# A change to a kernel

A Trainium2 kernel in Tile. Each change is traced through the code before it is run; then its result is given, and at the end why.

## The inputs

From the reference program:

~~~python
D_MODEL = 1024
BATCH = 1
SEQ = 256
DEPTH = 2
CHUNK = 64
Q_BLOCK = 128
MEM_LEN = 256
A_HEADS = 8
A_HEAD_DIM = 64
A_LEFT_CHUNKS = 8
A_BAND = (A_LEFT_CHUNKS + 1) * CHUNK
A_REL_MIN = -(CHUNK - 1)
A_REL_MAX = 256
A_REL_SIZE = A_REL_MAX - A_REL_MIN + 1
B_HEADS = 8
B_Q_LORA = 384
B_KV_LORA = 256
B_NOPE = 64
B_ROPE = 32
B_V = 64
ROPE_BASE = 10000.0
C_HEADS = 8
C_HEAD_DIM = 64
N_BRANCHES = 3
BRANCH_WIDTH = 512
A_COLS = 3 * A_HEADS * A_HEAD_DIM
B_COLS = B_Q_LORA + B_KV_LORA + B_ROPE
C_COLS = 3 * C_HEADS * C_HEAD_DIM
GATE_COLS = N_BRANCHES * D_MODEL
IN_COLS = A_COLS + B_COLS + C_COLS + C_HEADS + GATE_COLS
XA_HEADS = 4
XA_HEAD_DIM = 128
FFN_HIDDEN = ((8 * D_MODEL // 3 + 255) // 256) * 256
LN_EPS = 1e-5
RMS_EPS = 1e-6
CTX_LEN = 256
GRID_W = 64
A_WIDTH = 512
A_GROUPS = 4
CHUNK_2 = 128
B_QK_DIM = 64
B_V_DIM = 2 * B_QK_DIM
B_WIDTH = B_HEADS * B_V_DIM
QK_COLS = 2 * B_HEADS * B_QK_DIM
ROPE_THETA = 10000.0
C_WIDTH = 512
CONV_W = 3
N_BRANCH = 3
A_U = 0
def setup_inputs(seed=0):
    out = dict(first_inputs(seed))
    for name, value in second_inputs(seed + 1).items():
        if name != "x":
            out[name + "_2"] = value
    return out
def setup_inputs(seed=0):
    import zlib
    import numpy as np
    out = dict(_drawn_inputs(seed))
    spreads = {}
    factors = {'b_gate': 8.0,
     'b_q_norm': 8.0,
     'b_kv_norm': 8.0,
     'norm1_g_2': 4.497,
     'norm2_g_2': 18.791,
     'sgu_ln_g_2': 49.944,
     'sgu_b_2': 49.648,
     'q_norm_g_2': 29.551,
     'k_norm_g_2': 34.774,
     'lam_q1_2': 3.299,
     'lam_k1_2': 200.0,
     'lam_q2_2': 6.346,
     'lam_k2_2': 200.0,
     'subln_g_2': 200.0,
     'ffn_conv_b_2': 20.447}
    for name, (base, spread) in spreads.items():
        noise = np.random.default_rng([zlib.crc32(name.encode()), seed]).standard_normal(out[name].shape)
        drawn = base * np.exp(spread * noise) if base else spread * noise
        out[name] = __import__('jax').numpy.asarray(drawn.astype(out[name].dtype))
    for name, factor in factors.items():
        out[name] = (out[name] * factor).astype(out[name].dtype)
    return out
~~~

## The kernel

This version passes the check below. Parts that the changes do not touch are left out, as marked.

~~~python
import math
from contextlib import ExitStack
import concourse.bass as bass
import concourse.tile as tile
from concourse import mybir
from concourse._compat import with_exitstack
F32 = mybir.dt.float32
F32R = mybir.dt.float32r
I32 = mybir.dt.int32
AF = mybir.ActivationFunctionType
ALU = mybir.AluOpType
AX = mybir.AxisListType
PSUM = bass.MemoryType.PSUM
DRAM = bass.MemoryType.DRAM
L = 2
D = 1024
# ... lines 17 to 22 left out
def body(ctx: ExitStack, tc: tile.TileContext, A: dict, out: bass.AP):
    nc = tc.nc
    V = nc.vector
    SC = nc.scalar
    PE = nc.tensor
    GP = nc.gpsimd
    cst = ctx.enter_context(tc.tile_pool(name="cst", bufs=1))
    xp = ctx.enter_context(tc.tile_pool(name="xp", bufs=1))
    sm = ctx.enter_context(tc.tile_pool(name="sm", bufs=1))
# ... lines 32 to 47 stand in the diff
        return bank("m")
    def v3(ap, n):
        return ap.rearrange("p (a b) -> p a b", b=n)
    def wload(kt, n, srcs):
        wp = cfg["w"]
        raw = wp.tile([128, 1024], F32, name="raw", tag="raw", bufs=cfg["bufs"][0])
        r3 = v3(raw[:, :kt * n], n)
        for c0, ap in srcs:
            w = ap.shape[1]
            nc.sync.dma_start(out=r3[:, :, c0:c0 + w], in_=ap.rearrange("(k p) n -> p k n", p=128))
# ... lines 58 to 71 stand in the diff
            kn = min(kper, kt - k)
            rows = slice(k * 128, (k + kn) * 128)
            srcs = [(0, W[rows, c0:c0 + w0])]
            if extra is not None:
                srcs.append((w0, extra[rows, :]))
# ... lines 77 to 87 stand in the diff
                mult(t, tb)
            if hook is not None:
                hook()
        held = [load(k) for k in ks[len(ks) - tail:]]
        for tb in tbs:
            for t in held:
                mult(t, tb)
            emit(tb, accs[tb][:, :n])
    def gemm_T(xT, ntok, W, c0, ncb, kt=8, halves=0):
# ... lines 97 to 99 left out
        for cb in range(ncb):
# ... lines 101 to 113 left out
            cuts = [slice(0, ntok)] if cb >= halves else [slice(0, ntok // 2), slice(ntok // 2, ntok)]
            for cut in cuts:
                for kk in range(kt):
                    mm3(acc[:, j, cut], blocks[kk][0], blocks[kk][1], xT[0][:, kk, cut], xT[1][:, kk, cut],
# ... lines 118 to 130 stand in the diff
            V.scalar_tensor_tensor(out=t, in0=t, scalar=-0.5, in1=y, op0=ALU.mult, op1=ALU.mult)
            V.scalar_tensor_tensor(out=y, in0=t, scalar=1.5, in1=y, op0=ALU.add, op1=ALU.mult)
        return y
    def split(dst, ps, scale=None):
        hi, lo = dst
# ... lines 136 to 138 left out
        elif isinstance(scale, float):
            SC.activation(out=hi, in_=ps, func=AF.Copy, scale=scale)
            V.scalar_tensor_tensor(out=lo, in0=ps, scalar=scale, in1=hi, op0=ALU.mult, op1=ALU.subtract)
        else:
# ... lines 143 to 155 stand in the diff
            s = slice(tb * 128, tb * 128 + 128)
            split((dst[0][:, k:k + kn, s], dst[1][:, k:k + kn, s]), p3[:, :kn, :])
    def xt_tile():
        return xp.tile([128, 2, 8, 256], F32R, name="xT", tag="xT", bufs=2)
# ... lines 160 to 162 left out
    stage(p1, 4, 5, 5, g=3, m=5)
    cfg["narrow"] = True
# ... lines 165 to 177 stand in the diff
    for tb in range(2):
        t = x_tile()
        nc.sync.dma_start(out=t, in_=A["x"][0, tb * 128:(tb + 1) * 128, :])
        x.append(t)
    xT = xt_tile()
# ... lines 183 to 189 stand in the diff
    bsin = xo.tile([128, 2, 16], F32, name="bsin")
    halfpi = xo.tile([128, 1], F32, name="halfpi")
    V.memset(halfpi, math.pi / 2)
    posf = small()[:, :2]
# ... lines 194 to 196 left out
    for tb in range(2):
        V.tensor_scalar(out=v3(ang, 16)[:, tb, :], in0=invf, scalar1=posf[:, tb:tb + 1], scalar2=None, op0=ALU.mult)
    MAGIC = 12582912.0
    V.tensor_scalar(out=kk_, in0=ang, scalar1=1.0 / (2 * math.pi), scalar2=MAGIC, op0=ALU.mult, op1=ALU.add)
    V.tensor_scalar(out=kk_, in0=kk_, scalar1=MAGIC, scalar2=None, op0=ALU.subtract)
# ... lines 202 to 204 left out
        V.scalar_tensor_tensor(out=ang, in0=kk_, scalar=-cwc, in1=ang, op0=ALU.mult, op1=ALU.add)
    V.tensor_scalar(out=ang, in0=ang, scalar1=3.1415925, scalar2=-3.1415925, op0=ALU.min, op1=ALU.max)
    SC.activation(out=bsin, in_=v3(ang, 16), func=AF.Sin)
    V.scalar_tensor_tensor(out=ang, in0=ang, scalar=-1.0, in1=ang, op0=ALU.mult, op1=ALU.max)
    SC.activation(out=bcos, in_=v3(ang, 16), func=AF.Sin, scale=-1.0, bias=halfpi)
    def softmax_bank(s, ps, heads, nk, scale, bias=None, memset=None, sp=None):
        nh = len(heads)
        mx = small()[:, :nh]
        nm = small()[:, :nh]
        sums = small()[:, :nh]
        rs = small()[:, :nh]
# ... lines 216 to 222 left out
        V.tensor_reduce(out=mx, in_=src, axis=AX.X, op=ALU.max)
        V.tensor_scalar(out=nm, in0=mx, scalar1=-scale, scalar2=None, op0=ALU.mult)
# ... lines 225 to 230 left out
    def transpose_bank(P, s2d, n=4, bufs=None):
        ps = bank_m()
        p3 = v3(ps, 128)
        for j in range(n):
            PE.transpose(p3[:, j, :], s2d[:, j * 128:(j + 1) * 128], ident)
        pt = P.tile([128, 512], F32, name="pt", tag="pt", bufs=bufs or cfg["pt"])
        SC.copy(pt[:, :n * 128], ps[:, :n * 128])
        return v3(pt, 128)
# ... lines 239 to 267 left out
        for i, (cb, nb, ps) in enumerate(gen):
            V.tensor_copy(dst[:, cb:cb + nb, :], ps)
    def layer_norm(tb, r, st, gt, bt, xT_new):
        mv = small()[:, :2]
        V.bn_aggr(out=mv, in_=st)
        rstd = rsqrt(mv[:, 1:2], 1, 1.0, 1e-5)
        for hh in range(2):
# ... lines 275 to 279 left out
        if xT_new is not None:
            to_T(r, pair(xT_new), tb)
    def post_norm(P, lhs, W, kt, x, gname, bname, l, want_T=True, filler=None, hook=None):
        gt = P.tile([128, 1024], F32, name="lng", tag="lng", bufs=1)
# ... lines 284 to 291 stand in the diff
                V.scalar_tensor_tensor(out=xn[tb][:, cs], in0=x[tb][:, cs], scalar=ALPHA, in1=ps,
# ... lines 293 to 298 stand in the diff
        if filler is not None:
            filler()
# ... lines 301 to 320 stand in the diff
                def emit(tb, ps):
                    SC.copy(vv[:, tb, :], ps)
                gemm_N(xTp, (0, 1), W, c0, 512, emit)
                return vv
            def qk_T(c0):
                q = v3(kv_tile(), 256)
                evac_T(q, gemm_T(xTp, 256, W, c0, 4))
                return q
            va = nat_v(1024)
            qa = qk_T(0)
            ka = qk_T(512)
            ed = P.tile([128, 8, 384], F32, name="bias", tag="bias", bufs=1)
# ... lines 333 to 339 stand in the diff
            ya = y_tile()
            def sc64(q, k):
                def f(ps, h, qb, nk):
                    r = slice(64 * (h % 2), 64 * (h % 2) + 64)
# ... lines 344 to 356 left out
                def emit(tb, ps):
                    t = P.tile([128, 512], F32, name="sp", tag="sp", bufs=SP)
                    ss = small()[:, :1]
                    SC.activation(out=t[:, :n], in_=ps[:, :n], func=AF.Square, accum_out=ss)
                    if n == 256:
                        SC.copy(kr[:, tb, :], ps[:, 256:288])
                        V.tensor_tensor(out=lf[:, tb, :], in0=ps[:, 288:296], in1=bfg, op=ALU.add)
                    rs = rsqrt(ss, 1, 1.0 / n, 1e-6)
                    SC.mul(t[:, :n], ps[:, :n], rs)
                    pst = v3(bank_m(), 128)
                    for j in range(n // 128):
                        PE.transpose(pst[:, j, :], t[:, j * 128:(j + 1) * 128], ident)
                    for j in range(n // 128):
                        s = slice(tb * 128, tb * 128 + 128)
                        split((dst[0][:, j, s], dst[1][:, j, s]), pst[:, j, :], scale=g[:, j:j + 1])
# ... lines 372 to 400 left out
            for hg in range(2):
# ... lines 402 to 409 left out
                def emit_q(tb, ps, hg=hg):
                    p4 = v3(ps, 96)
                    t = P.tile([128, 512], F32, name="sp", tag="sp", bufs=SP)
                    t3 = v3(t[:, :384], 96)
# ... lines 414 to 421 left out
            yb = y_tile()
            branch_attention(P, sc96, pv64(vb), 96 ** -0.5, None, True, pair(yb))
            vc = nat_v(3232)
# ... lines 425 to 432 stand in the diff
            SC.activation(out=e, in_=e, func=AF.Ln, bias=1.0)
            V.tensor_sub(l2, mn, e)
            psF = bank_m()
            PE.matmul(psF[:, 0:8], tri, lf[:, 0, :], start=True, stop=True)
# ... lines 437 to 440 left out
            PE.matmul(psF[0:8, 256:384], lf[:, 0, :], ones, start=False, stop=True)
            Fq = P.tile([128, 2, 8], F32, name="Fq", tag="Fq")
            V.tensor_copy(Fq, v3(psF[:, 0:16], 8))
# ... lines 444 to 454 stand in the diff
                             in1=Fq[:, 1, :].unsqueeze(2).to_broadcast([128, 8, 256]), op=ALU.add)
            for o in (0, 256):
                GP.tensor_tensor(out=bc[:, :, o:o + 128], in0=bc[:, :, o:o + 128],
                                 in1=cmask.unsqueeze(1).to_broadcast([128, 8, 128]), op=ALU.add)
            mT = P.tile([128, 8, 256], F32, name="mT", tag="mT")
            def merge(n, y, fin):
                proj = gemm_T(y, 256, A["w_branch"][l, n], 0, 8, kt=4)
                gate = gemm_T(xTp, 256, W, 3752 + n * 1024, 8)
                for (cb, nb, gps), (_, _, pps) in zip(gate, proj):
                    g = P.tile([128, 2, 256], F32, name="g", tag="g", bufs=2)
                    for j in range(nb):
                        SC.activation(out=g[:, j, :], in_=gps[:, j, :], func=AF.Tanh, scale=0.5,
                                      bias=bgh[:, n * 8 + cb + j:n * 8 + cb + j + 1])
# ... lines 468 to 483 left out
    def mem_T(P):
        memT = xt_tile()
# ... lines 486 to 493 stand in the diff
        evac_T(kx, gemm_T(memT, 256, A["xa_w_kv"][l], 0, 4))
        return kx
    def mem_v(l, memT):
        vx = v3(kv_tile(), 512)
        def emit(tb, ps):
            SC.copy(vx[:, tb, :], ps)
        gemm_N(memT, (0, 1), A["xa_w_kv"][l], 512, 512, emit)
        return vx
    modd = dp.tile([L, 2, 6144], F32, name="modd")
    scT = xo.tile([128, 8, 32], F32, name="scT")
# ... lines 504 to 514 stand in the diff
            V.tensor_tensor(out=scT[:, :, s], in0=th[:, s * 8:s * 8 + 8], in1=ps[:, s * 8:s * 8 + 8], op=ALU.mult)
    def ada_steps():
        for l in range(L):
            for grp in range(3):
                acc = bank_m()
                for k in range(8):
                    P, nbuf = cfg["ada"]
                    for hf in range(2):
                        raw = P.tile([128, 1024], F32, name="adar", tag="adar", bufs=nbuf)
                        c0 = grp * 2048 + hf * 1024
                        nc.sync.dma_start(out=raw, in_=A["ada_w_2"][l, k * 128:(k + 1) * 128, c0:c0 + 1024])
                        for jj in range(2):
                            j = hf * 2 + jj
                            PE.matmul(acc[32 * j:32 * j + 32, :], scT[:, k, :], raw[:, jj * 512:(jj + 1) * 512],
                                      start=k == 0, stop=k == 7)
                    if k == 7:
# ... lines 531 to 542 stand in the diff
        cfg["ada"] = (P, nbuf)
        for _ in range(n):
            next(ada_it)
# ... lines 546 to 552 stand in the diff
                mem["k"] = mem_k(l, mem["T"])
            x, xT = post_norm(P, pair(mfin), A["w_mix_out"][l], 8, x, "ln_mix_g", "ln_mix_b", l, filler=fill_k)
            kx = mem["k"]
# ... lines 556 to 576 left out
            for qb in range(2):
                ops = v3(bank_m(), 128)
                for h in range(4):
                    for kt in range(2):
                        PE.matmul(ops[:, h, :], vx[:, kt, h * 128:h * 128 + 128],
                                  pts[qb, h // 2][:, (h % 2) * 2 + kt, :], start=kt == 0, stop=kt == 1)
# ... lines 583 to 589 stand in the diff
            uu = gemm_T(pair(xT), 256, Wgu, FF1, 22)
            for (cb, nb, gps), (_, _, ups) in zip(gg, uu):
# ... lines 592 to 602 left out
            x, xT = post_norm(P, pair(hT), A["ffn_w_down"][l], 22, x, "ln_ffn_g", "ln_ffn_b", l, want_T=l < L - 1,
# ... lines 604 to 616 stand in the diff
    def mod_row(P, l, s, i):
        t = P.tile([128, 1024], F32, name="md", tag="md", bufs=5)
        bcast_load(t, modd[l, s:s + 1, i * 1024:(i + 1) * 1024])
        return t
    def modulated(P, l, streams, gname, i0):
        hT = wide_xT()
        g = P.tile([128, 1024], F32, name="md", tag="md", bufs=5)
        bcast_load(g, A[gname][l:l + 1, :])
        for s in streams:
            sh = mod_row(P, l, s, i0)
            sc = mod_row(P, l, s, i0 + 1)
            V.scalar_tensor_tensor(out=sc, in0=sc, scalar=1.0, in1=g, op0=ALU.add, op1=ALU.mult)
            for tb in (2 * s, 2 * s + 1):
                h = P.tile([128, 1024], F32, name="ht", tag="ht", bufs=2)
                ss = small()[:, :1]
                SC.activation(out=h, in_=xs[tb], func=AF.Square, accum_out=ss)
                rs = rsqrt(ss, 1, 1.0 / D, 1e-6)
                for hh in range(2):
                    cs = slice(hh * 512, (hh + 1) * 512)
                    V.scalar_tensor_tensor(out=h[:, cs], in0=xs[tb][:, cs], scalar=rs, in1=sc[:, cs],
                                           op0=ALU.mult, op1=ALU.mult)
                    V.tensor_tensor(out=h[:, cs], in0=h[:, cs], in1=sh[:, cs], op=ALU.add)
                to_T(h, hT, tb)
        return hT
    def residual(P, l, streams, i, lhs, W, kt):
        tbs = [tb for s in streams for tb in (2 * s, 2 * s + 1)]
        gr = {s: mod_row(P, l, s, i) for s in streams}
        for c in range(2):
            cs = slice(c * 512, (c + 1) * 512)
            def emit(tb, ps, cs=cs):
# ... lines 647 to 653 stand in the diff
        ns = len(streams)
        ntok = 256 * ns
# ... lines 656 to 674 stand in the diff
            subs = P.tile([128, 1], F32, name="subs", tag="subs")
            V.tensor_scalar(out=subs, in0=subg, scalar1=1.0 - lam_init, scalar2=None, op0=ALU.mult)
            lamt = v3(sp_tile()[:, :256], 64)
# ... lines 678 to 684 left out
            nlam = P.tile([128, 1], F32, name="nlam", tag="nlam")
            V.tensor_tensor(out=nlam, in0=le[:, 1:2], in1=le[:, 0:1], op=ALU.subtract)
            V.tensor_scalar(out=nlam, in0=nlam, scalar1=lam_init, scalar2=None, op0=ALU.subtract)
            osc = P.tile([128, 3], F32, name="osc", tag="osc")
# ... lines 689 to 694 left out
            V.tensor_tensor(out=osc[:, 2:3], in0=osc[:, 2:3], in1=osc[:, 0:1], op=ALU.mult)
            gains = P.tile([128, 2, 64], F32, name="gains", tag="gains")
            tabs = P.tile([128, 2, 2, 2, 64], F32, name="tabs", tag="tabs")
# ... lines 698 to 704 stand in the diff
                s4 = gsw.rearrange("p (g h f) -> p g h f", g=2, h=2)
                for hf in range(2):
                    V.tensor_copy(s4[:, :, hf, :], g4[:, :, 1 - hf, :])
                for w, gv in enumerate((gains[:, i, :], gsw)):
# ... lines 709 to 820 stand in the diff
                SC.copy(x_, ps)
                SC.activation(out=t_, in_=ps, func=AF.Square)
                V.tensor_scalar(out=t_, in0=t_, scalar1=0.044715, scalar2=1.0, op0=ALU.mult, op1=ALU.add)
# ... lines 824 to 830 left out
            def emit_sv(tb, ps):
                gv = gelu2(ps)
                st = small()[:, :6]
                mv = small()[:, :2]
                V.bn_stats(out=st, in_=gv)
# ... lines 836 to 842 stand in the diff
            for cb, nb, ps in gemm_T(hT, ntok, W, 0, 4):
                gu = gelu2(flat(ps))
                mp = v3(bank_m(), ntok)
# ... lines 846 to 873 left out
            for (cb, nb, gc), (_, _, xi), (_, _, gb) in zip(*zc):
# ... lines 875 to 880 left out
                for j in range(nb):
# ... lines 882 to 885 left out
                    for t, o in ((0, 0), (2, 2)):
                        V.scalar_tensor_tensor(out=g3[:, ss_, :], in0=pd[:, ss_, o:o + 256], scalar=w_(t),
                                               in1=g3[:, ss_, :], op0=ALU.mult, op1=ALU.add)
                V.tensor_tensor(out=g, in0=g, in1=flat(gb), op=ALU.mult)
# ... lines 890 to 896 stand in the diff
                        tp = bank_m()
                        t3 = v3(tp, 128)
                        for j in range(4):
                            PE.transpose(t3[:, j, :], Q[tb][:, 4 * hh + j, :], ident)
                        s = slice(tb * 128, tb * 128 + 128)
                        split((yb[:, 0, 4 * hh:4 * hh + 4, s], yb[:, 1, 4 * hh:4 * hh + 4, s]), t3, scale=subs)
                merge(1, pair(yb), A["w_br_b_2"][l], 8)
# ... lines 904 to 917 stand in the diff
                u3 = v3(u, 256)
                p3 = v3(flat(ps), 256)
                for j in range(nb):
                    c = cb + j
                    ss_ = slice(j * ns, (j + 1) * ns)
                    SC.activation(out=u3[:, ss_, :], in_=p3[:, ss_, :], func=AF.Identity, scale=fcw[:, 1, c:c + 1],
                                  bias=fcb[:, c:c + 1])
# ... lines 925 to 942 left out
    for tb in range(2):
# ... lines 944 to 952 left out
_OUTS = [((1, 256, 1024), "float32")]
# ... lines 954 to 969 left out
    rb = np.asarray(inputs["a_rel_bias"])
# ... lines 971 to 985 left out
    shape, dtype = _OUTS[0]
# ... lines 987 to 991 left out
~~~

## The check

Each version is built for the chip and then run in the instruction-level simulator with its race detector on. The run must end, and the outputs must be finite and agree with the reference within bounds. A version can fail by a data race, a semaphore race, a deadlock, NaN or inf, wrong values, a read of memory that it has not written, or a refusal by the build. The simulator fills memory that was never written with NaN and refuses most reads of bytes that still belong to an earlier tile. Tile gives a tile its slot at its first write; tiles of one tag take their slots in the order in which the code first writes them, while other ready work may be reordered; a deadlock over slots is found when the kernel is built.

## Change 1, to the kernel above

~~~diff
--- before.py
+++ after.py
@@ -32,16 +32,21 @@
     dp = ctx.enter_context(tc.tile_pool(name="dp", bufs=1, space=DRAM))
     SP = 4
     SP2 = 4
-    cfg = {}
+    cfg = {"pool": 0}
+    NPOOL = 0
     def stage(stack, raw, hi, lo, **banks):
-        cfg["w"] = stack.enter_context(tc.tile_pool(name="wp", bufs=1))
+        cfg["w"] = stack.enter_context(tc.tile_pool(name="wp", bufs=1, reuse_waits="tile"))
         cfg["bufs"] = (raw, hi, lo)
-        cfg["ps"] = stack.enter_context(tc.tile_pool(name="ps", bufs=1, space=PSUM))
+        cfg["ps"] = stack.enter_context(tc.tile_pool(name="ps", bufs=1, space=PSUM, reuse_waits="tile"))
         cfg["banks"] = banks
     def bank(tag):
         return cfg["ps"].tile([128, 512], F32, name="acc_" + tag, tag=tag, bufs=cfg["banks"][tag])
-    def small():
-        return sm.tile([128, 16], F32, name="sm", tag="sm", bufs=32)
+    def small(n=8, tag="sm"):
+        if tag == "sa":
+            return sm.tile([128, 8], F32, name="sa", tag="sa", bufs=24)
+        if n > 8:
+            return sm.tile([128, 16], F32, name="sm16", tag="sm16", bufs=8)
+        return sm.tile([128, 8], F32, name="sm", tag="sm", bufs=32)
     def bank_g():
         return bank("g")
     def bank_m():
@@ -58,14 +63,16 @@
         hi = wp.tile([128, 1024], F32R, name="whi", tag="whi", bufs=cfg["bufs"][1])
         lo = wp.tile([128, 1024], F32R, name="wlo", tag="wlo", bufs=cfg["bufs"][2])
         SC.copy(hi[:, :kt * n], raw[:, :kt * n])
-        V.tensor_sub(lo[:, :kt * n], raw[:, :kt * n], hi[:, :kt * n])
+        (GP if cfg["pool"] > 0 else V).tensor_tensor(out=lo[:, :kt * n], in0=raw[:, :kt * n], in1=hi[:, :kt * n],
+                                                     op=ALU.subtract)
+        cfg["pool"] -= 1
         return v3(hi[:, :kt * n], n), v3(lo[:, :kt * n], n)
     def mm3(acc, sh, sl, mh, ml, first, last):
         PE.matmul(acc, sh, mh, start=first, stop=False)
         PE.matmul(acc, sh, ml, start=False, stop=False)
         PE.matmul(acc, sl, mh, start=False, stop=last)
     def gemm_N(xT, tbs, W, c0, n, emit, kt=8, extra=None, tail=0, hook=None):
-        accs = {tb: bank("s" if i >= 2 else "g") for i, tb in enumerate(tbs)}
+        accs = {}
         kper = min(2, kt)
         w0 = n if extra is None else n - extra.shape[1]
         def load(k):
@@ -77,11 +84,14 @@
             return k, kn, wload(kn, n, srcs)
         def mult(tile_, tb):
             k, kn, (wh, wl) = tile_
+            if tb not in accs:
+                accs[tb] = bank("g")
             s = slice(tb * 128, tb * 128 + 128)
             for j in range(kn):
                 kk = k + j
                 mm3(accs[tb][:, :n], xT[0][:, kk, s], xT[1][:, kk, s], wh[:, j, :], wl[:, j, :], kk == 0, kk == kt - 1)
         ks = list(range(0, kt, kper))
+        tail = min(tail, len(ks))
         for k in ks[:len(ks) - tail]:
             t = load(k)
             for tb in tbs:
@@ -118,13 +128,12 @@
                         kk == 0, kk == kt - 1)
             if j == nb - 1:
                 yield cb - j, nb, acc
-    def rsqrt(src, n, mul, eps):
-        v = small()[:, :n]
-        y = small()[:, :n]
-        t = small()[:, :n]
+    def rsqrt(src, n, mul, eps, tag="sm"):
+        v = small(tag=tag)[:, :n]
+        y = small(tag=tag)[:, :n]
+        t = small(tag=tag)[:, :n]
         V.tensor_scalar(out=v, in0=src, scalar1=mul, scalar2=eps, op0=ALU.mult, op1=ALU.add)
-        V.tensor_scalar(out=y.bitcast(I32), in0=v.bitcast(I32), scalar1=1, scalar2=None, op0=ALU.logical_shift_right)
-        V.tensor_scalar(out=y.bitcast(I32), in0=y.bitcast(I32), scalar1=-1.0, scalar2=float(0x5F3759DF),
+        V.tensor_scalar(out=y.bitcast(I32), in0=v.bitcast(I32), scalar1=-0.5, scalar2=float(0x5F3759DF),
                         op0=ALU.mult, op1=ALU.add)
         for _ in range(3):
             V.tensor_tensor(out=t, in0=y, in1=v, op=ALU.mult)
@@ -143,13 +152,13 @@
             SC.mul(hi, ps, scale)
             V.scalar_tensor_tensor(out=lo, in0=ps, scalar=scale, in1=hi, op0=ALU.mult, op1=ALU.subtract)
     def bcast_load(t, row):
-        GP.dma_start(out=t, in_=row.to_broadcast([128, row.shape[1]]))
+        nc.sync.dma_start(out=t, in_=row.to_broadcast([128, row.shape[1]]))
     ident = cst.tile([128, 128], F32, name="ident")
-    GP.dma_start(out=ident, in_=A["c_ident"])
-    def to_T(nat, dst, tb, kt=8):
+    nc.sync.dma_start(out=ident, in_=A["c_ident"])
+    def to_T(nat, dst, tb, kt=8, tag="m"):
         for k in range(0, kt, 4):
             kn = min(4, kt - k)
-            ps = bank_m()
+            ps = bank(tag)
             p3 = v3(ps, 128)
             for j in range(kn):
                 PE.transpose(p3[:, j, :], nat[:, (k + j) * 128:(k + j + 1) * 128], ident)
@@ -165,13 +174,13 @@
     cfg["pt"] = 3
     xo = p1.enter_context(tc.tile_pool(name="p1", bufs=1))
     tri = xo.tile([128, 128], F32, name="tri")
-    GP.dma_start(out=tri, in_=A["c_tri"])
+    nc.sync.dma_start(out=tri, in_=A["c_tri"])
     cmask = xo.tile([128, 128], F32, name="cmask")
-    GP.dma_start(out=cmask, in_=A["c_cmask"])
+    nc.sync.dma_start(out=cmask, in_=A["c_cmask"])
     ones = xo.tile([128, 128], F32, name="ones")
     V.memset(ones, 1.0)
     def x_tile():
-        return xp.tile([128, 1024], F32, name="x", tag="x", bufs=4)
+        return xp.tile([128, 1024], F32, name="x", tag="x", bufs=2)
     def kv_tile():
         return xo.tile([128, 1024], F32, name="kv", tag="kv", bufs=6)
     x = []
@@ -183,7 +192,7 @@
     for tb in range(2):
         to_T(x[tb], pair(xT), tb)
     posi = xo.tile([128, 2], I32, name="posi")
-    GP.dma_start(out=posi, in_=A["positions"].rearrange("o (b p) -> p (o b)", p=128))
+    nc.sync.dma_start(out=posi, in_=A["positions"].rearrange("o (b p) -> p (o b)", p=128))
     invf = xo.tile([128, 16], F32, name="invf")
     bcast_load(invf, A["c_invf"])
     bcos = xo.tile([128, 2, 16], F32, name="bcos")
@@ -284,8 +293,8 @@
         bt = P.tile([128, 1024], F32, name="lnb", tag="lnb", bufs=1)
         bcast_load(gt, A[gname][l:l + 1, :])
         bcast_load(bt, A[bname][l:l + 1, :])
-        xn = [x_tile() for _ in range(2)]
-        st = [small()[:, :12].rearrange("p (a b) -> p a b", b=6) for _ in range(2)]
+        xn = x
+        st = [small(12)[:, :12].rearrange("p (a b) -> p a b", b=6) for _ in range(2)]
         for c in range(2):
             def emit(tb, ps, c=c):
                 cs = slice(c * 512, (c + 1) * 512)
@@ -293,6 +302,7 @@
                                        op0=ALU.mult, op1=ALU.add)
                 V.bn_stats(out=st[tb][:, c, :], in_=xn[tb][:, cs])
             gemm_N(lhs, (0, 1), W, c * 512, 512, emit, kt=kt, tail=min(4, kt // 2) if c else 0, hook=hook)
+        cfg["pool"] = NPOOL
         xTn = xt_tile() if want_T else None
         for tb in range(2):
             layer_norm(tb, xn[tb], st[tb], gt, bt, xTn)
@@ -301,20 +311,20 @@
         return xn, xTn
     def mixer(l, xT):
         W = A["w_in"][l]
-        with tc.tile_pool(name="mix", bufs=1) as P:
+        with tc.tile_pool(name="mix", bufs=1, reuse_waits="tile") as P:
             xTp = pair(xT)
             def y_tile():
                 return P.tile([128, 2, 4, 256], F32R, name="y", tag="y", bufs=2)
             bg = P.tile([128, 24], F32, name="bg", tag="bg")
-            GP.dma_start(out=bg, in_=A["b_gate"][l].rearrange("n (c p) -> p (n c)", p=128))
+            nc.sync.dma_start(out=bg, in_=A["b_gate"][l].rearrange("n (c p) -> p (n c)", p=128))
             bgh = P.tile([128, 24], F32, name="bgh", tag="bgh")
             V.tensor_scalar(out=bgh, in0=bg, scalar1=0.5, scalar2=None, op0=ALU.mult)
             bfg = P.tile([128, 8], F32, name="bfg", tag="bfg")
             bcast_load(bfg, A["b_forget"][l:l + 1, :])
             gq = P.tile([128, 3], F32, name="gq", tag="gq")
-            GP.dma_start(out=gq, in_=A["b_q_norm"][l].rearrange("(c p) -> p c", p=128))
+            nc.sync.dma_start(out=gq, in_=A["b_q_norm"][l].rearrange("(c p) -> p c", p=128))
             gkv = P.tile([128, 2], F32, name="gkv", tag="gkv")
-            GP.dma_start(out=gkv, in_=A["b_kv_norm"][l].rearrange("(c p) -> p c", p=128))
+            nc.sync.dma_start(out=gkv, in_=A["b_kv_norm"][l].rearrange("(c p) -> p c", p=128))
             def nat_v(c0):
                 v = kv_tile()
                 vv = v3(v, 512)
@@ -333,7 +343,7 @@
             rb = A["rb"]
             for hh in range(2):
                 hk = P.tile([128, 4, 256], F32, name="hk", tag="bq", bufs=2)
-                GP.dma_start(out=hk, in_=bass.AP(rb.tensor, offset=rb.offset + (l * 8 + hh * 4) * 384,
+                nc.sync.dma_start(out=hk, in_=bass.AP(rb.tensor, offset=rb.offset + (l * 8 + hh * 4) * 384,
                                                  ap=[[1, 128], [384, 4], [1, 256]]))
                 SC.copy(ed[:, 4 * hh:4 * hh + 4, 0:256], hk[:, :, ::-1])
             V.memset(ed[0:64, :, 192:256], NEG)
@@ -425,8 +435,8 @@
             qc = qk_T(2208)
             kc = qk_T(2720)
             l2 = lf.rearrange("p a b -> p (a b)")
-            e = small()
-            mn = small()
+            e = small(16)
+            mn = small(16)
             V.scalar_tensor_tensor(out=e, in0=l2, scalar=-1.0, in1=l2, op0=ALU.mult, op1=ALU.max)
             V.tensor_scalar(out=mn, in0=l2, scalar1=0.0, scalar2=None, op0=ALU.min)
             SC.activation(out=e, in_=e, func=AF.Exp, scale=-1.0)
@@ -444,11 +454,11 @@
             nF = P.tile([8, 256], F32, name="nF", tag="nF")
             V.tensor_scalar(out=nF, in0=psF[0:8, 128:384], scalar1=-1.0, scalar2=None, op0=ALU.mult)
             fd = dp.tile([8, 256], F32, name=f"fd{l}")
-            GP.dma_start(out=fd, in_=nF)
+            nc.sync.dma_start(out=fd, in_=nF)
             bc = P.tile([128, 8, 384], F32, name="bias", tag="bias", bufs=1)
             fdr = fd.rearrange("h (o k) -> o h k", o=1)
-            GP.dma_start(out=bc[:, :, 0:128], in_=fdr[:, :, 0:128].to_broadcast([128, 8, 128]))
-            GP.dma_start(out=bc[:, :, 128:384], in_=fdr.to_broadcast([128, 8, 256]))
+            nc.sync.dma_start(out=bc[:, :, 0:128], in_=fdr[:, :, 0:128].to_broadcast([128, 8, 128]))
+            nc.sync.dma_start(out=bc[:, :, 128:384], in_=fdr.to_broadcast([128, 8, 256]))
             GP.tensor_tensor(out=bc[:, :, 0:128], in0=bc[:, :, 0:128],
                              in1=Fq[:, 0, :].unsqueeze(2).to_broadcast([128, 8, 128]), op=ALU.add)
             GP.tensor_tensor(out=bc[:, :, 128:384], in0=bc[:, :, 128:384],
@@ -486,8 +496,8 @@
         for tb in range(2):
             for hf in range(2):
                 t = P.tile([128, 512], F32, name="sp", tag="sp", bufs=SP)
-                GP.dma_start(out=t, in_=A["mem"][0, tb * 128:(tb + 1) * 128, hf * 512:hf * 512 + 512])
-                to_T(t, (memT[:, 0, hf * 4:hf * 4 + 4], memT[:, 1, hf * 4:hf * 4 + 4]), tb, kt=4)
+                nc.sync.dma_start(out=t, in_=A["mem"][0, tb * 128:(tb + 1) * 128, hf * 512:hf * 512 + 512])
+                to_T(t, (memT[:, 0, hf * 4:hf * 4 + 4], memT[:, 1, hf * 4:hf * 4 + 4]), tb, kt=4, tag="g")
         return pair(memT)
     def mem_k(l, memT):
         kx = v3(kv_tile(), 256)
@@ -504,11 +514,11 @@
     def ada_prep():
         V.memset(scT, 0.0)
         cc = xo.tile([16, 128], F32, name="cc")
-        GP.dma_start(out=cc[0:8, :], in_=A["c_2"].rearrange("o (k p) -> (o k) p", p=128))
-        GP.dma_start(out=cc[8:16, :], in_=A["c_ctx_2"].rearrange("(k p) -> k p", p=128))
+        nc.sync.dma_start(out=cc[0:8, :], in_=A["c_2"].rearrange("o (k p) -> (o k) p", p=128))
+        nc.sync.dma_start(out=cc[8:16, :], in_=A["c_ctx_2"].rearrange("(k p) -> k p", p=128))
         ps = bank_m()
         PE.transpose(ps[:, 0:16], cc, ident[0:16, 0:16])
-        th = small()
+        th = small(16)
         SC.activation(out=th, in_=ps[:, 0:16], func=AF.Tanh, scale=0.5)
         V.tensor_scalar(out=th, in0=th, scalar1=0.5, scalar2=0.5, op0=ALU.mult, op1=ALU.add)
         for s in range(2):
@@ -531,12 +541,12 @@
                         ab = P.tile([128, 512], F32, name="ab", tag="ab", bufs=1)
                         for j in range(4):
                             c0 = grp * 2048 + j * 512
-                            GP.dma_start(out=ab[32 * j:32 * j + 32, :],
+                            nc.sync.dma_start(out=ab[32 * j:32 * j + 32, :],
                                          in_=A["ada_b_2"][l:l + 1, c0:c0 + 512].to_broadcast([32, 512]))
                         V.tensor_tensor(out=ab, in0=ab, in1=acc, op=ALU.add)
                         for j in range(4):
                             c0 = grp * 2048 + j * 512
-                            GP.dma_start(out=modd[l, :, c0:c0 + 512], in_=ab[32 * j:32 * j + 2, :])
+                            nc.sync.dma_start(out=modd[l, :, c0:c0 + 512], in_=ab[32 * j:32 * j + 2, :])
                     yield
     ada_it = ada_steps()
     def ada(n, P, nbuf):
@@ -546,7 +556,7 @@
     ada_prep()
     for l in range(L):
         mfin = mixer(l, xT)
-        with tc.tile_pool(name="xa", bufs=1) as P:
+        with tc.tile_pool(name="xa", bufs=1, reuse_waits="tile") as P:
             mem = {}
             def fill_k(l=l):
                 mem["T"] = mem_T(P)
@@ -583,7 +593,7 @@
                 qs = slice(qb * 128, qb * 128 + 128)
                 split((oT[:, 0, 0:4, qs], oT[:, 1, 0:4, qs]), ops)
             x, xT = post_norm(P, pair(oT), A["xa_w_o"][l], 4, x, "ln_xa_g", "ln_xa_b", l, filler=lambda: ada(8, P, 8))
-        with tc.tile_pool(name="ffn", bufs=1) as P:
+        with tc.tile_pool(name="ffn", bufs=1, reuse_waits="tile") as P:
             hT = P.tile([128, 2, 22, 256], F32R, name="hT", tag="hT")
             Wgu = A["ffn_w_gu"][l]
             gg = gemm_T(pair(xT), 256, Wgu, 0, 22)
@@ -604,13 +614,14 @@
                               hook=hook)
     p1.close()
     xs = list(x)
+    xc = ctx.enter_context(tc.tile_pool(name="xc", bufs=1, reuse_waits="tile"))
     p2 = ctx.enter_context(ExitStack())
-    stage(p2, 3, 4, 4, g=2, s=4, m=2)
+    stage(p2, 3, 4, 4, g=4, s=2, m=2)
     cfg["narrow"] = False
     cfg["pt"] = 2
     for tb in range(2):
-        t = x_tile()
-        GP.dma_start(out=t, in_=A["ctx_2"][0, tb * 128:(tb + 1) * 128, :])
+        t = xc.tile([128, 1024], F32, name="xc", tag="xc", bufs=2)
+        nc.sync.dma_start(out=t, in_=A["ctx_2"][0, tb * 128:(tb + 1) * 128, :])
         xs.append(t)
     def wide_xT():
         return tuple(xp.tile([128, 8, 512], F32R, name="xT", tag="xT", bufs=2) for _ in range(2))
@@ -647,7 +658,8 @@
                 t = P.tile([128, 512], F32, name="rs", tag="rs", bufs=2)
                 V.tensor_tensor(out=t, in0=gr[tb // 2][:, cs], in1=ps, op=ALU.mult)
                 V.tensor_tensor(out=xs[tb][:, cs], in0=xs[tb][:, cs], in1=t, op=ALU.add)
-            gemm_N(lhs, tbs, W, c * 512, 512, emit, kt=kt)
+            gemm_N(lhs, tbs, W, c * 512, 512, emit, kt=kt, tail=4 if c else 0)
+        cfg["pool"] = NPOOL
     GC = math.sqrt(2.0 / math.pi)
     for l in range(L):
         streams = (0, 1) if l == 0 else (0,)
@@ -656,19 +668,19 @@
         qtbs = list(range(2 * ns))
         lam_init = 0.8 - 0.6 * math.exp(-0.3 * l)
         W = A["w_in_2"][l]
-        with tc.tile_pool(name="h1", bufs=1) as P:
-            hT = modulated(P, l, (0, 1), "norm1_g_2", 0)
-        with tc.tile_pool(name="mix2", bufs=1) as P:
+        with tc.tile_pool(name="h1", bufs=1, reuse_waits="tile") as P:
+            hT = modulated(P, l, (1, 0), "norm1_g_2", 0)
+        with tc.tile_pool(name="mix2", bufs=1, reuse_waits="tile") as P:
             def sp_tile():
                 return P.tile([128, 516], F32, name="sp", tag="sp", bufs=SP2)
             def col(name, ap, n):
                 t = P.tile([128, n], F32, name=name, tag=name)
-                GP.dma_start(out=t, in_=ap)
+                nc.sync.dma_start(out=t, in_=ap)
                 return t
             wsT = P.tile([128, 4, 128], F32, name="wsT", tag="wsT")
-            GP.dma_start(out=wsT, in_=A["sgu_wT"][l].rearrange("g q p -> q g p"))
+            nc.sync.dma_start(out=wsT, in_=A["sgu_wT"][l].rearrange("g q p -> q g p"))
             bsb = P.tile([128, 4, 128], F32, name="bsb", tag="bsb")
-            GP.dma_start(out=bsb, in_=A["sgu_b_2"][l:l + 1].to_broadcast([128, 4, 128]))
+            nc.sync.dma_start(out=bsb, in_=A["sgu_b_2"][l:l + 1].to_broadcast([128, 4, 128]))
             lng = col("lngs", A["sgu_ln_g_2"][l].rearrange("(c p) -> p c", p=128), 4)
             cw = col("cw", A["conv_w_2"][l].rearrange("t (c p) -> p (t c)", p=128), 12)
             subg = col("subg", A["subln_g_2"][l].rearrange("(p o) -> p o", o=1), 1)
@@ -698,7 +710,7 @@
             rc = sp_tile()[:, :256].rearrange("p (w b d) -> p w b d", w=2, d=64)
             gsw = sp_tile()[:, :64]
             for i, nm in enumerate(("c_rcos", "c_rsin")):
-                GP.dma_start(out=rc[:, i], in_=A[nm].rearrange("(b p) d -> p b d", p=128))
+                nc.sync.dma_start(out=rc[:, i], in_=A[nm].rearrange("(b p) d -> p b d", p=128))
             for i, nm in enumerate(("q_norm_g_2", "k_norm_g_2")):
                 bcast_load(gains[:, i, :], A[nm][l:l + 1, :])
                 g4 = gains[:, i].rearrange("p (g h f) -> p g h f", g=2, h=2)
@@ -709,112 +721,136 @@
                     V.tensor_tensor(out=tabs[:, i, w], in0=rc[:, w],
                                     in1=gv.unsqueeze(1).to_broadcast([128, 2, 64]), op=ALU.mult)
             att = ExitStack()
-            PA = att.enter_context(tc.tile_pool(name="att", bufs=1))
+            PA = att.enter_context(tc.tile_pool(name="att", bufs=1, reuse_waits="tile"))
             KT = PA.tile([128, 8, 512], F32, name="KT", tag="KT")
             Vt = PA.tile([128, 4, 1024], F32, name="Vt", tag="Vt")
             rq = {}
-            def qk_emit(which, hg, dst):
+            qk = P.tile([128, 4096], F32, name="qk", tag="y", bufs=1)
+            def qk_emit(which, hg, held):
                 def emit(tb, ps):
+                    i = 4 * (1 - which) + tb
+                    c = qk[:, i * 512:i * 512 + 512]
+                    held[tb] = c
+                    c8 = v3(c, 64)
                     sq = sp_tile()[:, :512]
                     ss = small()[:, :8]
+                    ca = c.rearrange("p (h a d) -> p a h d", a=2, d=64)
+                    SC.copy(ca, ps.rearrange("p (a h d) -> p a h d", a=2, d=64))
                     SC.activation(out=sq, in_=ps, func=AF.Square)
                     V.tensor_reduce(out=ss, in_=v3(sq, 64), axis=AX.X, op=ALU.add)
                     rs = rsqrt(ss, 8, 1.0 / 64, 1e-6)
                     if which == 0:
                         V.tensor_scalar(out=rq[tb][:, :, 4 * hg:4 * hg + 4], in0=rs.rearrange("p (a h) -> p a h", a=2),
                                         scalar1=0.125, scalar2=None, op0=ALU.mult)
-                        SC.copy(sq, ps)
                     else:
-                        V.tensor_tensor(out=v3(sq, 64), in0=v3(ps, 64), in1=rs.unsqueeze(2).to_broadcast([128, 8, 64]),
-                                        op=ALU.mult)
-                    nat = sp_tile()[:, :512]
-                    n4 = nat.rearrange("p (h a d) -> p a h d", a=2, d=64)
-                    sq4 = sq.rearrange("p (a h d) -> p a h d", a=2, d=64)
+                        for a_ in range(2):
+                            V.tensor_tensor(out=ca[:, a_], in0=ca[:, a_], op=ALU.mult,
+                                            in1=rs[:, 4 * a_:4 * a_ + 4].unsqueeze(2).to_broadcast([128, 4, 64]))
                     if tb < 2:
-                        T1 = tabs[:, which, 0, tb:tb + 1, :].to_broadcast([128, 8, 64])
                         t2 = sp_tile()[:, :512]
                         u5 = t2.rearrange("p (m h f) -> p m h f", h=2, f=16)
-                        s5 = sq.rearrange("p (m h f) -> p m h f", h=2, f=16)
+                        s5 = c.rearrange("p (m h f) -> p m h f", h=2, f=16)
                         T2 = tabs[:, which, 1, tb, :].rearrange("p (g h f) -> p g h f", g=2, h=2)
                         for hf in range(2):
                             V.tensor_tensor(out=u5[:, :, hf, :].rearrange("p (m g) f -> p m g f", g=2),
                                             in0=s5[:, :, 1 - hf, :].rearrange("p (m g) f -> p m g f", g=2),
                                             in1=T2[:, :, hf, :].unsqueeze(1).to_broadcast([128, 8, 2, 16]), op=ALU.mult)
-                        V.tensor_tensor(out=v3(sq, 64), in0=v3(sq, 64), in1=T1, op=ALU.mult)
-                        t24 = t2.rearrange("p (a h d) -> p a h d", a=2, d=64)
-                        V.tensor_tensor(out=n4, in0=sq4, in1=t24, op=ALU.add)
+                        V.tensor_tensor(out=c8, in0=c8,
+                                        in1=tabs[:, which, 0, tb:tb + 1, :].to_broadcast([128, 8, 64]), op=ALU.mult)
+                        V.tensor_tensor(out=c, in0=c, in1=t2, op=ALU.add)
                     else:
-                        for a_ in range(2):
-                            V.tensor_tensor(out=n4[:, a_], in0=sq4[:, a_],
-                                            in1=gains[:, which:which + 1, :].to_broadcast([128, 4, 64]), op=ALU.mult)
-                    tp = bank_m()
-                    t3 = v3(tp, 128)
+                        V.tensor_tensor(out=c8, in0=c8, in1=gains[:, which:which + 1, :].to_broadcast([128, 8, 64]),
+                                        op=ALU.mult)
+                return emit
+            def qk_gemm(which, hg, c0, tbs):
+                held = {}
+                gemm_N(hT, tbs, W, c0 + hg * 256, 512, qk_emit(which, hg, held),
+                       extra=W[:, c0 + 512 + hg * 256:c0 + 512 + hg * 256 + 256], tail=2)
+                return held
+            def qk_T(held, dst):
+                for tb, c in held.items():
+                    t3 = v3(bank_g(), 128)
                     for j in range(4):
-                        PE.transpose(t3[:, j, :], nat[:, j * 128:(j + 1) * 128], ident)
+                        PE.transpose(t3[:, j, :], c[:, j * 128:(j + 1) * 128], ident)
                     SC.copy(dst(tb), t3)
-                return emit
-            def qk_gemm(which, c0, tbs, dst):
-                for hg in range(2):
-                    gemm_N(hT, tbs, W, c0 + hg * 256, 512, qk_emit(which, hg, lambda tb, hg=hg: dst(tb, hg)),
-                           extra=W[:, c0 + 512 + hg * 256:c0 + 512 + hg * 256 + 256])
-            qk_gemm(1, 2048, range(4), lambda tb, hg: KT[:, 4 * hg:4 * hg + 4, tb * 128:tb * 128 + 128])
-            for c in range(2):
-                def emit(tb, ps, c=c):
-                    SC.copy(Vt[:, tb, c * 512:c * 512 + 512], ps)
-                gemm_N(hT, range(4), W, 3072 + c * 512, 512, emit)
+            order = (2, 3, 0, 1)
             Q = {}
             for tb in qtbs:
                 Q[tb] = P.tile([128, 8, 128], F32, name="Q", tag="Q", bufs=4)
                 rq[tb] = P.tile([128, 2, 8], F32, name="rq", tag="rq", bufs=4)
-            qk_gemm(0, 1024, qtbs, lambda tb, hg: Q[tb][:, 4 * hg:4 * hg + 4, :])
-            def attend(tb):
+            def k_gemm(hg):
+                return qk_gemm(1, hg, 2048, order)
+            def q_gemm(hg):
+                return qk_gemm(0, hg, 1024, qtbs)
+            def k_T(held, hg):
+                qk_T(held, lambda tb: KT[:, 4 * hg:4 * hg + 4, tb * 128:tb * 128 + 128])
+            def q_T(held, hg):
+                qk_T(held, lambda tb: Q[tb][:, 4 * hg:4 * hg + 4, :])
+            def v_gemm(hg):
+                def emit(tb, ps):
+                    SC.copy(Vt[:, tb, hg * 512:hg * 512 + 512], ps)
+                gemm_N(hT, order, W, 3072 + hg * 512, 512, emit, tail=2)
+            def attend(hh, tb):
                 kts = range(4) if tb < 2 else range(2, 4)
                 k0 = kts[0] * 128
                 nk = 128 * len(kts)
+                o3 = v3(bank_m(), 128)
+                for h in range(4 * hh, 4 * hh + 4):
+                    pss = [bank("s")[:, :nk] for _ in range(2)]
+                    for a_ in range(2):
+                        r = slice(64 * a_, 64 * a_ + 64)
+                        PE.matmul(pss[a_], Q[tb][r, h, :], KT[r, h, k0:512], start=True, stop=True)
+                    mx = small(tag="sa")[:, :2]
+                    nm = small(tag="sa")[:, :2]
+                    sums = small(tag="sa")[:, :2]
+                    rs = small(tag="sa")[:, :2]
+                    for a_ in range(2):
+                        V.tensor_reduce(out=mx[:, a_:a_ + 1], in_=pss[a_], axis=AX.X, op=ALU.max)
+                    V.scalar_tensor_tensor(out=nm, in0=mx, scalar=-1.0, in1=rq[tb][:, :, h], op0=ALU.mult, op1=ALU.mult)
+                    p = [PA.tile([128, 512], F32, name="ap", tag="ap", bufs=4)[:, :nk] for _ in range(2)]
+                    for a_ in range(2):
+                        SC.activation(out=p[a_], in_=pss[a_], func=AF.Exp, scale=rq[tb][:, a_, h:h + 1],
+                                      bias=nm[:, a_:a_ + 1], accum_out=sums[:, a_:a_ + 1])
+                    V.reciprocal(rs, sums)
+                    V.tensor_scalar(out=rs[:, 1:2], in0=rs[:, 1:2], scalar1=nlam, scalar2=None, op0=ALU.mult)
+                    SC.mul(p[0], p[0], rs[:, 0:1])
+                    V.scalar_tensor_tensor(out=p[0], in0=p[1], scalar=rs[:, 1:2], in1=p[0], op0=ALU.mult, op1=ALU.add)
+                    pt = transpose_bank(P, p[0], len(kts))
+                    for i, kt in enumerate(kts):
+                        PE.matmul(o3[:, h % 4, :], pt[:, i, :], Vt[:, kt, h * 128:h * 128 + 128],
+                                  start=i == 0, stop=i == len(kts) - 1)
+                SC.mul(Q[tb][:, 4 * hh:4 * hh + 4, :], o3, osc[:, 0:1])
+            def head_norm(tb):
+                ss = small(tag="sa")[:, :8]
                 for hh in range(2):
-                    ob = bank_m()
-                    o3 = v3(ob, 128)
-                    for h in range(4 * hh, 4 * hh + 4):
-                        pss = [bank("s")[:, :nk] for _ in range(2)]
-                        for a_ in range(2):
-                            r = slice(64 * a_, 64 * a_ + 64)
-                            PE.matmul(pss[a_], Q[tb][r, h, :], KT[r, h, k0:512], start=True, stop=True)
-                        mx = small()[:, :2]
-                        nm = small()[:, :2]
-                        sums = small()[:, :2]
-                        rs = small()[:, :2]
-                        for a_ in range(2):
-                            V.tensor_reduce(out=mx[:, a_:a_ + 1], in_=pss[a_], axis=AX.X, op=ALU.max)
-                        V.scalar_tensor_tensor(out=nm, in0=mx, scalar=-1.0, in1=rq[tb][:, :, h], op0=ALU.mult, op1=ALU.mult)
-                        p = [PA.tile([128, 512], F32, name="ap", tag="ap", bufs=6)[:, :nk] for _ in range(2)]
-                        for a_ in range(2):
-                            SC.activation(out=p[a_], in_=pss[a_], func=AF.Exp, scale=rq[tb][:, a_, h:h + 1],
-                                          bias=nm[:, a_:a_ + 1], accum_out=sums[:, a_:a_ + 1])
-                        V.reciprocal(rs, sums)
-                        V.tensor_scalar(out=rs[:, 1:2], in0=rs[:, 1:2], scalar1=nlam, scalar2=None, op0=ALU.mult)
-                        V.tensor_scalar(out=p[0], in0=p[0], scalar1=rs[:, 0:1], scalar2=None, op0=ALU.mult)
-                        V.scalar_tensor_tensor(out=p[0], in0=p[1], scalar=rs[:, 1:2], in1=p[0], op0=ALU.mult, op1=ALU.add)
-                        pt = transpose_bank(P, p[0], len(kts))
-                        for i, kt in enumerate(kts):
-                            PE.matmul(o3[:, h % 4, :], pt[:, i, :], Vt[:, kt, h * 128:h * 128 + 128],
-                                      start=i == 0, stop=i == len(kts) - 1)
-                    SC.mul(Q[tb][:, 4 * hh:4 * hh + 4, :], o3, osc[:, 0:1])
-                ss = small()[:, :8]
-                for hh in range(2):
-                    sq = sp_tile()[:, :512]
+                    sq = PA.tile([128, 512], F32, name="ap", tag="ap", bufs=4)
                     o = Q[tb][:, 4 * hh:4 * hh + 4, :]
                     V.tensor_tensor(out=v3(sq, 128), in0=o, in1=o, op=ALU.mult)
                     V.tensor_reduce(out=ss[:, 4 * hh:4 * hh + 4], in_=v3(sq, 128), axis=AX.X, op=ALU.add)
-                fin = small()[:, :8]
+                fin = small(tag="sa")[:, :8]
                 V.tensor_scalar(out=fin, in0=ss, scalar1=osc[:, 2:3], scalar2=None, op0=ALU.is_le)
-                rs = rsqrt(ss, 8, 1.0 / 128, osc[:, 1:2])
+                rs = rsqrt(ss, 8, 1.0 / 128, osc[:, 1:2], tag="sa")
                 V.tensor_tensor(out=rs, in0=rs, in1=fin, op=ALU.mult)
                 for hh in range(2):
                     o = Q[tb][:, 4 * hh:4 * hh + 4, :]
                     V.tensor_tensor(out=o, in0=o, in1=rs[:, 4 * hh:4 * hh + 4].unsqueeze(2).to_broadcast([128, 4, 128]),
                                     op=ALU.mult)
+            k0 = k_gemm(0)
+            v_gemm(0)
+            k_T(k0, 0)
+            q0 = q_gemm(0)
+            v_gemm(1)
+            q_T(q0, 0)
             for tb in qtbs:
-                attend(tb)
+                attend(0, tb)
+            k1 = k_gemm(1)
+            q1 = q_gemm(1)
+            k_T(k1, 1)
+            q_T(q1, 1)
+            for tb in qtbs:
+                attend(1, tb)
+            for tb in qtbs:
+                head_norm(tb)
             def gelu2(ps):
                 x_ = sp_tile()[:, :512]
                 t_ = sp_tile()[:, :512]
@@ -836,7 +872,7 @@
                 V.bn_aggr(out=mv, in_=st)
                 rs = rsqrt(mv[:, 1:2], 1, 1.0, 4e-6)
                 V.tensor_scalar(out=sv[:, tb, :], in0=gv, scalar1=mv[:, 0:1], scalar2=rs, op0=ALU.subtract, op1=ALU.mult)
-            gemm_N(hT, qtbs, W, 512, 512, emit_sv)
+            gemm_N(hT, qtbs, W, 512, 512, emit_sv, tail=2)
             def y_tile():
                 return P.tile([128, 2, 4, ntok], F32R, name="y", tag="y", bufs=1)
             ya = y_tile()
@@ -890,7 +926,7 @@
                 split((yc[:, 0, cb:cb + nb, :], yc[:, 1, cb:cb + nb, :]), v3(g, ntok))
             merge(2, pair(yc), A["w_br_c_2"][l], 4)
             att.close()
-            with tc.tile_pool(name="yb", bufs=1) as PB:
+            with tc.tile_pool(name="yb", bufs=1, reuse_waits="tile") as PB:
                 yb = PB.tile([128, 2, 8, ntok], F32R, name="yb", tag="yb")
                 for tb in qtbs:
                     for hh in range(2):
@@ -904,14 +940,14 @@
             mfin = wide_xT()
             for cb in range(8):
                 split((mfin[0][:, cb, 0:ntok], mfin[1][:, cb, 0:ntok]), mT[:, cb, :], scale=0.5)
-        with tc.tile_pool(name="ffn2", bufs=1) as P:
+        with tc.tile_pool(name="ffn2", bufs=1, reuse_waits="tile") as P:
             residual(P, l, streams, 2, mfin, A["w_out_2"][l], 8)
             h2T = modulated(P, l, streams, "norm2_g_2", 3)
             fcw = P.tile([128, 3, 44], F32, name="fcw", tag="fcw")
             for t in range(3):
-                GP.dma_start(out=fcw[:, t, :], in_=A["ffn_conv_w_2"][l, t].rearrange("(c p) -> p c", p=128))
+                nc.sync.dma_start(out=fcw[:, t, :], in_=A["ffn_conv_w_2"][l, t].rearrange("(c p) -> p c", p=128))
             fcb = P.tile([128, 44], F32, name="fcb", tag="fcb")
-            GP.dma_start(out=fcb, in_=A["ffn_conv_b_2"][l].rearrange("(c p) -> p c", p=128))
+            nc.sync.dma_start(out=fcb, in_=A["ffn_conv_b_2"][l].rearrange("(c p) -> p c", p=128))
             Wu = A["ffn_up_2"][l]
             def conv(ps, cb, nb):
                 u = P.tile([128, 512], F32, name="u", tag="u", bufs=4)
~~~

### Trace

1. The hunks in order:
   - `stage`, `bank`, `small`: pools take `reuse_waits="tile"`; `small` splits into tags `sm` (8 wide, 32), `sm16` (16 wide, 8) and `sa` (8 wide, 24).
   - `wload`: subtract through `tensor_tensor`, with an engine chosen by `cfg["pool"]`.
   - `gemm_N`: banks are taken lazily, all from "g"; `tail` is clamped.
   - `rsqrt`: one seed instruction fewer, and a tag.
   - The GP DMAs move to `nc.sync`.
   - `to_T` gains a bank tag; `mem_T` uses "g".
   - `x_tile` goes from 4 buffers to 2, `xn = x`; the context stream moves to a new pool `xc`.
   - Stage 2 banks go from g=2, s=4, m=2 to g=4, s=2, m=2.
   - `residual` gets tail 4; `modulated` takes streams (1, 0).
   - Attention is rewritten around a tile `qk`, tag `y`, with two head groups; `ap` goes from 6 to 4.

2. Does any caller overrun an 8-column `small`? The printed wide users were updated: `small(12)[:, :12]`, `e = small(16)`, `mn = small(16)`, `th = small(16)`. The others take `[:, :1]`, `[:, :2]`, `[:, :6]`, `[:, :8]`, `:nh` or, in `rsqrt`, `:n` with n 1 or 8. Two `st` tiles live in `sm16`, which has 8 slots. Callers in the omitted lines cannot be checked.

3. `cfg = {"pool": 0}` and `NPOOL = 0`: the test `cfg["pool"] > 0` is false at the first load and the count only falls, so V always does the subtraction. `stage` adds keys without replacing the dict, so the name exists.

4. Can the held loads exhaust the weight slots? In `residual`, kt=8 gives `ks` = 0,2,4,6. With tail 4 the first loop is empty and four loads are held: 4 hi of 4 and 4 lo of 4. Raw has 3 slots, but a raw tile is finished once hi and lo are made, so the fourth load proceeds. The mults then run with all four resident. For kt=22 there are 11 loads: seven stream through, and the last four reuse slots whose mults come earlier. The first-stage tails are at most 4 against 5 slots. No wait closes on itself.

5. PSUM. `accs[tb] = bank("g")` precedes the first matmul of each tb, where `kk == 0` gives start. With four blocks and tail 2, loads 0 and 2 touch all four g banks, then held 4 and 6 finish each bank before `emit`. The new `emit` in `qk_emit` takes no bank. The next gemm's first bank waits only on the first emit's reads. Total 4+2+2 = 8 banks; stage 1 is 3+5 = 8.

6. Does m=2 suffice in `attend`? `o3` is created before the heads, but its first write follows `transpose_bank` of head 0. The order is transpose h0, o3, transposes h1, h2, h3. Each transpose bank is freed by `SC.copy(pt...)`; o3 by `SC.mul(Q...)`. In the next call the transpose takes the free bank, and o3' waits for that mul, which depends on nothing in the next call. `s`=2 serves one pair; the next pair waits for the two Exp reads. Slower, yet acyclic.

7. Three gemm generators are zipped in the conv branch (`gc`, `xi`, `gb`). The bank choice in `gemm_T` is left out. Four g banks would hold three accumulators; nothing visible shows it taking "s".

8. `qk` is 4096 wide. `i = 4 * (1 - which) + tb`: K fills 0..3, Q fills 4..7; the last slice ends at 8*512 = 4096. Is a slot overwritten too early? `k_T(k0, 0)` comes before `k1 = k_gemm(1)`, and `q_T(q0, 0)` before `q_gemm(1)`. These are accesses of one tile, which Tile orders. The tag `y` has one buffer: `ya` is first written after both `q_T` calls and after `attend`, so qk's last reader precedes it.

9. Layout: ps is (a h d). `SC.copy(ca, ps.rearrange("p (a h d) -> p a h d"...))` stores c as (h a d). `ss` is reduced from `sq`, still in ps order, so rs column 4a+h matches `rs[:, 4 * a_:4 * a_ + 4]` against `ca[:, a_]`. The rope tables are the same for all eight 64-wide groups, so permuting the groups is harmless. `u5` is filled from c before c is multiplied by T1, and then `t2` is added. The transpose of `c[:, j*128...]` gives partition rows (a d), which `slice(64 * a_, ...)` expects. Q keeps no rs factor; `rq` carries it, as in the old code.

10. Head-group order. `attend(0, tb)` reads Q heads 0..3, KT heads 0..3, Vt columns 0..511 and rq columns 0..3. The writers are `q_T(q0, 0)`, `k_T(k0, 0)`, `v_gemm(0)` and `emit` with hg=0, all earlier. `SC.mul` overwrites Q heads 0..3 after their score matmuls. `q_T(q1, 1)` then writes heads 4..7 only. `v_gemm(1)` covers 512..1023 before `attend(1)`. K covers blocks 2,3,0,1, so all four. For layer 1, qtbs is 0,1 and k0 is 0. `head_norm` runs after both halves.

11. `ap` with 4: a pair per head, then `sq`; each ends at its transpose or reduce. `SC.mul(p[0], p[0], rs[:, 0:1])` is a per-partition scale with equal operands, legal. The accumulator output `sums` precedes the reciprocal under Tile's order.

12. `rsqrt`: the Trainium skill's VectorE page says integer operands are converted to fp32, exact only below 2^24. The seed bits*-0.5 + 0x5F3759DF is rounded by up to some hundred units, a relative error near 1e-5, and three Newton steps remove that. The shift floor that was dropped is half a unit. Positive v gives a positive integer.

13. DMA on sync. The Trainium skill's DMA page ties casts and accumulation to GpSimd; every moved transfer is a plain copy. Destinations are F32 or the I32 `posi`; the sources' declarations are not printed, and nothing shows a cast. Descriptor counts are small: `bg` has 128*24 = 3072 runs, far below 65,535 per engine. `fd` and `modd` go out and back through DRAM tiles that Tile tracks.

14. `xn = x`: the update reads and writes the same columns `cs` in one elementwise instruction, and each column half is written once. Matmuls read `lhs`, never x. `xn[tb]` in `layer_norm` was already the residual tile. Nothing printed reads the old x afterwards.

15. Space: `x` loses 8 KiB and `xc` takes 8 KiB in stage 2; `ap` loses 4 KiB. In layer 0, y was already 16 KiB, so qk adds none there; layer 1 has smaller ntok tiles. The small tags grow from 2048 to 2304 bytes.

16. `modulated` with (1, 0): md needs g plus two pairs, five of five. `xs[2]` and `xs[3]` are loaded from `ctx_2` before. `h` is split per tb, so order does not alter values.

17. Weighing: no printed line yields a fault. The riskiest new access is the rewriting of `qk` by the second head group, closed by `k_T(k0, 0)` and `q_T(q0, 0)` standing before it, and by tag `y` being next written after `q_T(q1, 1)`. Residual doubt lies in the omitted `gemm_T` bank choice and in `reuse_waits`. The forecast is a pass.

Verdict before the run: it passes the check (chance of passing: 77 in 100).

### Result

The version passed the check.

## Why change 1 passed

A near version deadlocked:

~~~text
DeadlockException: Deadlock detected!
Tile qk_13506 (needed by I-13509, InstTensorCopy from kernel.py::736) is waiting for a slot of tag 'qk' (without tag= or offset=, a tile's tag is its name) of pool 'att' (bufs=3); all of that tag's slots are held by qk_13397, qk_13432, qk_13467.
Tile whi_14368 (needed by I-14370, InstTensorCopy from kernel.py::65) is waiting for a slot of tag 'whi' (without tag= or offset=, a tile's tag is its name) of pool 'wp' (bufs=4); all of that tag's slots are held by whi_13536, whi_13571, whi_13602, whi_13609.
[cut]
~~~

From that version to this one:

~~~diff
--- before.py
+++ after.py
@@ -726,7 +726,9 @@
             Vt = PA.tile([128, 4, 1024], F32, name="Vt", tag="Vt")
             rq = {}
+            qk = P.tile([128, 4096], F32, name="qk", tag="y", bufs=1)
             def qk_emit(which, hg, held):
                 def emit(tb, ps):
-                    c = PA.tile([128, 512], F32, name="qk", tag="qk", bufs=3)
+                    i = 4 * (1 - which) + tb
+                    c = qk[:, i * 512:i * 512 + 512]
                     held[tb] = c
                     c8 = v3(c, 64)
~~~

The place most likely to break is the life of the K blocks between `qk_emit` and `qk_T`. `k_gemm(0)` emits four blocks in `order = (2, 3, 0, 1)`, and the transposes that finish with them stand after `v_gemm(0)`, in `k_T(k0, 0)`. Later `k1` and `q1` are held together: eight blocks in layer 0, six in layer 1, where `qtbs` has two.

In the near version each block took a slot of tag "qk" with `bufs=3`. The message shows three holders and `qk_13506` waiting, likely the fourth block of `k_gemm(1)`. Its copy cannot start, so its "g" bank is not drained. `q_gemm(1)`, whose emits need "qk" slots too, needs that bank for its fourth block. The transposes that would free the slots take `bank_g()` after it, and tiles of one tag are first written in code order. The four held `whi` fit `q_gemm(1)` stuck at that bank; that link is likely, as the message names only the slots.

Here `c = qk[:, i * 512:i * 512 + 512]` gives eight sections of one tile, so after its first write no emit waits for a slot for its block. Sections 0 to 3 are rewritten only after `k_T(k0, 0)`, sections 4 to 7 only after `q_T(q0, 0)`. The rule: blocks alive before their first release must fit the tag's slots when the consumer that frees them needs a bank that cannot come free until the stalled emit has run.

On a chip. No chip run of this version is shown, and a pass in the simulator leaves that open.

The trace in hindsight. The forecast was right. Steps 5 and 8 decided it: the emit takes no bank, and the eight sections are refilled only after their transposes. Neither asked whether an emit could stall on a slot, which is the near version's failure.

Step 3 is false in "the count only falls": `cfg["pool"] = NPOOL` sets it back to 0 in `post_norm` and `residual`; it is never above 0. Step 11 is false in "each ends at its transpose or reduce": `p[1]` ends at the `scalar_tensor_tensor` into `p[0]`.

The pass settles, for the check, the doubts about the left-out bank choice in `gemm_T` (step 7), unseen `small` callers (step 2) and `reuse_waits`.

To carry over. When a change moves the consumer of a matmul's emitted blocks behind another matmul group, count the blocks alive before the first consumer against their tag's slots, and check whether that consumer needs a bank queued behind the stalled emit.
